# A change to a kernel

A Trainium2 kernel in raw Bass. Each change is traced through the code before it is run; then its result is given, and at the end why.

## The inputs

From the reference program:

~~~python
D_MODEL = 1024
BATCH = 1
SEQ = 256
DEPTH = 2
CHUNK = 64
Q_BLOCK = 128
HEAD_DIM = 64
H_SPARSE = 8
H_FOX = 8
H_IDX = 8
D_IDX = 64
TOPK_MAX = 256
ROPE_THETA = 500000.0
ROT_DIM = HEAD_DIM // 4
ROT_DIM_IDX = D_IDX // 4
D_FF = 2816
CONV_W = 3
N_BRANCH = 2
EPS = 1e-6
NEG_INF = -1e30
W_SPARSE = H_SPARSE * HEAD_DIM
W_FOX = H_FOX * HEAD_DIM
IN_SPLITS = (W_SPARSE, HEAD_DIM, HEAD_DIM, H_IDX * D_IDX, D_IDX, H_IDX,
             W_FOX, W_FOX, W_FOX, H_FOX, N_BRANCH * D_MODEL)
N_IN = W_SPARSE + 2 * HEAD_DIM + H_IDX * D_IDX + D_IDX + H_IDX + 3 * W_FOX + H_FOX + N_BRANCH * D_MODEL
N_BRANCH_2 = 5
BRANCH_W = D_MODEL // 4
HG_HEADS = 4
HG_DK = BRANCH_W // HG_HEADS
HG_CHUNK = 64
CONF_K = 31
SC_K = 3
AT_HEADS = 4
AT_KV_HEADS = 2
AT_HD = BRANCH_W // AT_HEADS
AT_BLOCK = 128
AT_WINDOW = 128
REL_BUCKETS = 32
REL_MAX_DIST = 128
MEM_LEN = 256
MEM_HEADS = 4
MEM_HD = BRANCH_W // MEM_HEADS
IN_WIDTH = sum(IN_COLS)
F32 = jnp.float32
_drawn_inputs = setup_inputs
def setup_inputs(seed=0):
    out = dict(first_inputs(seed))
    for name, value in second_inputs(seed + 1).items():
        if name != "x":
            out[name + "_2"] = value
    return out
def setup_inputs(seed=0):
    import zlib
    import numpy as np
    out = dict(_drawn_inputs(seed))
    spreads = {}
    factors = {'conf_dw_b_2': 10.362,
     'conf_ln_b_2': 18.98,
     'attn_sink_2': 39.475,
     'mem_norm_2': 8.0,
     'hg_lb_logits_2': 7.636,
     'hg_onorm_2': 4.532,
     'conf_ln_g_2': 7.125,
     'rel_bias_2': 4.856}
    for name, (base, spread) in spreads.items():
        noise = np.random.default_rng([zlib.crc32(name.encode()), seed]).standard_normal(out[name].shape)
        drawn = base * np.exp(spread * noise) if base else spread * noise
        out[name] = jnp.asarray(drawn.astype(out[name].dtype))
    for name, factor in factors.items():
        out[name] = (out[name] * factor).astype(out[name].dtype)
    return out
~~~

## The kernel

This version passes the check below. Parts that the changes do not touch are left out, as marked.

~~~python
from contextlib import ExitStack
import numpy as np
import concourse.bass as bass
from concourse import mybir
F32 = mybir.dt.float32
F32R = mybir.dt.float32r
I32 = mybir.dt.int32
U8 = mybir.dt.uint8
ACT = mybir.ActivationFunctionType
ALU = mybir.AluOpType
AX_X = mybir.AxisListType.X
P = 128
S = 256
D = 1024
KD = D // P
NT = S // P
# ... lines 17 to 20 left out
DH = 64
# ... lines 22 to 35 left out
BUCKETS, MAX_DIST, WINDOW = 32, 128, 128
# ... lines 37 to 48 left out
        self.bank, self.free, self.taken, self.ready = n % BANKS, n // BANKS, n // BANKS + 1, None
class Step:
    def __init__(self, kind, subs, first, l=None, t=None, j=None, i=None, k=None, n=None, v=None, W=None,
                 H=None, q=None, a=None, hs=None, g=None, e=None, ps=None, psb=None, what=None, name=None,
# ... lines 53 to 57 left out
        self.kind, self.subs, self.first, self.upto = kind, subs, first, None
        self.l, self.t, self.j, self.i, self.k, self.n, self.v = l, t, j, i, k, n, v
        self.W, self.H, self.q, self.a, self.hs, self.g, self.e = W, H, q, a, hs, g, e
        self.ps, self.psb, self.what, self.name, self.src, self.after, self.prev = ps, psb, what, name, src, after, prev
        self.mode, self.hn, self.which, self.chunk, self.part, self.eng, self.nv = mode, hn, which, chunk, part, eng, nv
        self.np_, self.atts, self.pair, self.grp, self.turned, self.hp, self.slot = np_, atts, pair, grp, turned, hp, slot
        self.values, self.norms, self.tp, self.pvs, self.base, self.br, self.other = values, norms, tp, pvs, base, br, other
        self.scale, self.lag, self.dir, self.prevn, self.k0, self.k1, self.ys = scale, lag, dir, prevn, k0, k1, ys
        self.gate, self.sc_taken, self.last_ready, self.group, self.early = gate, sc_taken, last_ready, group, early
class Plan:
    def __init__(self):
        self.steps, self.chunks, self.blocks = [], [], []
# ... lines 70 to 84 left out
        b.ready = self.n_ready
# ... lines 86 to 105 left out
        for st in steps:
            st.group = steps
        return steps
    def add(self, kind, subs=(), **more):
        st = Step(kind, list(subs), self.first, **more)
        if st.subs:
            for b, _ in st.subs:
                self.block_last[b] = st.last_ready
            b, o = st.subs[-1]
            self.first = b + 1 if o == SUB - 1 else b
        self.steps.append(st)
        return st
def tile_cols(name, lead, pieces, rows=D, row0=0):
    return [(name, lead, row0 + k * P, pieces) for k in range(rows // P)]
def plan():
# ... lines 121 to 123 left out
        return p.add(kind, subs=tile, ps=b, last_ready=b.ready, **more)
# ... lines 125 to 129 left out
        st = p.add("mod", chunk=len(p.chunks) - 1, l=l, g=g, part=part, ps=p.full_bank(),
                   n=p.count("mod_rows") if part == 3 else p.counts.get("mod_rows", 0), after=state["parts"])
# ... lines 132 to 149 left out
    def att(name, l, t, H, W, slot, after, values, mid=()):
        a = p.count("att")
        hs = p.count("att_heads", H)
        prev = state.get(("L", slot))
        for hp in range(H // 2):
            b = p.full_bank()
            p.add("lg", name=name, l=l, t=t, hp=hp, H=H, W=W, slot=slot, a=a, hs=hs, ps=b, prev=prev,
                  after=after if hp == 0 else [])
            if mid and mid[hp]:
                mid[hp]()
        p.add("ex", name=name, l=l, t=t, H=H, W=W, slot=slot, a=a, hs=hs)
        return dict(name=name, l=l, t=t, H=H, W=W, slot=slot, a=a, hs=hs, values=values)
    def att_out(c, mid=None):
        mid = list(mid or [])
        H = c["H"]
        norms = p.counts["norm"]
        tps = []
        def tp(hp):
            b = p.full_bank()
            n = p.count("tp")
            tps.append(p.add("tp", hp=hp, ps=b, n=n, **c))
            state[("L", c["slot"])] = b
        def pv(hp):
            p.add("pv", hp=hp, norms=norms, after=c["values"] if hp == 0 else [], n=p.count("pv"), tp=tps[hp], **c)
        tp(0)
        for hp in range(1, H // 2):
            tp(hp)
            if mid:
                mid.pop(0)()
            pv(hp - 1)
        if mid:
            mid.pop(0)()
        pv(H // 2 - 1)
        for f in mid:
            f()
        p.add("no", pvs=p.counts["pv"], **c)
# ... lines 186 to 189 left out
    def stats(after, src, tiles=None):
# ... lines 191 to 206 left out
    def norm(kind, after, src, i=None, rooted=False, mods=False, **more):
# ... lines 208 to 224 left out
        more = dict(v=p.count("mod_v"), eng="vector") if by_vector else dict(ps=p.full_bank())
# ... lines 226 to 229 left out
    one = first_mod(1, 1, True)
# ... lines 231 to 245 left out
    for l in range(L1):
# ... lines 247 to 262 left out
        ev = pair("tm", c1, what="c1", q=0)
        if l == 0:
            p.together(firsts.pop("tm"))
        ev = ev + pair("tm", qi[0:2], what="qi", q=0)
# ... lines 267 to 270 left out
        ev = ev + pair("tm", qi[2:4], what="qi", q=1)
        if l == 0:
            p.add("setup")
        def bias(h):
# ... lines 275 to 292 left out
        turned_a = [p.add("tr", grp=1, j=j, n=min(2, 5 - j), ps=p.full_bank(), l=l).ps for j in (0, 2, 4)]
# ... lines 294 to 316 left out
        def gate():
# ... lines 318 to 325 left out
        def choosing():
            choose()
            gate()
        choose()
        f0 = att("fox", l, 0, 8, P, 0, qk, v_taken, [choosing, choosing, choosing, None])
# ... lines 331 to 339 stand in the diff
        ots.append(att_turn(f1, 4))
        att_out(s1, [gate, gate])
        ots.append(att_turn(s0, 0))
        gate()
        ots.append(att_turn(s1, 0))
        gate()
        for q in range(4):
            ya = p.matrix([tile_cols("w_branch_a", l, [(P * (2 * q + i), P)], 512) for i in range(2)] +
                          [tile_cols("w_branch_b", l, [(P * (2 * q + i), P)], 512) for i in range(2)])
            for i in range(2):
                u = fm("y1", ya[i], j=2 * q + i, br=0, l=l, after=ots)
# ... lines 351 to 398 left out
def plan2(p, fm, plain, norm, stats, att, att_out, att_turn, x_stats):
# ... lines 400 to 420 left out
    kv_taken.append([st.ps for st in p.together([fm("p2", k1[j], what="mk", j=j, l=1, src="mem") for j in range(2)])])
# ... lines 422 to 431 left out
    def zend(l):
# ... lines 433 to 446 left out
        for half in range(2):
# ... lines 448 to 458 left out
    for l in range(L2):
# ... lines 460 to 469 left out
        for c, tiles in by_name:
# ... lines 471 to 484 left out
        a0 = att("mem", l, 0, 4, S, 0, mq + kv_taken[l], kv_taken[l])
# ... lines 486 to 490 left out
        for j in range(2):
            aq.append(fm("p2", t["aq"][j], what="aq", j=j, l=l, src="h").ps)
        conv()
        a1 = att("mem", l, 1, 4, S, 1, mq, [])
        ak = []
        for j in range(2):
            ak.append(fm("p2", t["ak"][j], what="ak", j=j, l=l, src="h").ps)
        conv()
        av = token_tiles(t["av"], 1, what="av", l=l, src="h")
# ... lines 500 to 512 stand in the diff
        att_out(w0, [filled(lambda j=j: svu.append(fm("sv", t["sv"][j], j=j, l=l, after=[scu[j].ps]).ps), j == 0)
                     for j in range(2)])
        p.add("sconv", l=l, after=svu + [u.ps for u in sbu])
# ... lines 516 to 518 left out
        att_out(w1, [lambda: z("sc", l, t["sz"], [()] * 2, 0.5)])
# ... lines 520 to 522 left out
        zend(l)
# ... lines 524 to 530 left out
        p.add("hgscan", l=l)
# ... lines 532 to 534 left out
            def add():
                st = p.add("hgs", l=l, v=v, e=[p.full_bank() for _ in range(2)], after=[])
                sc_taken.extend(st.e)
            return add
        def hgd(v):
            return lambda: p.add("hgd", l=l, v=v, n=p.count("hgd"))
        def hgm(v):
# ... lines 542 to 547 stand in the diff
            p.add("hgo", l=l, ps=b, after=hv, sc_taken=sc_taken)
        def hg_norm():
            p.add("hgn", l=l, ps=p.full_bank(), n=p.count("hgn"))
        steps = [[] for _ in range(16)]
        begin = (0, 1, 3, 4, 6, 7, 9, 10)
        for i, v in zip(begin, range(7, -1, -1)):
            steps[i].append(hgd(v))
            steps[i + 1].insert(0, hgm(v))
        steps[0].append(lambda: p.add("hgs", l=l, v=-1, e=[p.full_bank() for _ in range(2)], after=hq))
        for i, v in zip(begin, range(7, -1, -1)):
# ... lines 558 to 564 stand in the diff
        gates("sc", l)
        gates("at", l)
        gates("mem", l)
        z("cf", l, two("w_in_2", l, OFF2["cz"]), [()] * 2, 0.25)
        zend(l)
        gates("cf", l)
        z("hg", l, two("w_in_2", l, OFF2["hz"]), [()] * 2, 0.5)
        zend(l)
        gates("hg", l)
        p.add("m2end", l=l)
# ... lines 575 to 592 left out
    for st in p.steps:
        first_ones = st.kind == "mod" and st.g == 0 and st.part == 3 or st.kind == "norm"
        st.upto = min(st.first + SPLIT, len(p.blocks)) - 1 if begun else 1 if first_ones else -1
# ... lines 596 to 602 left out
    place = {c: i for i, c in enumerate(order)}
    p.chunks = [p.chunks[c] for c in order]
    p.block_chunk = [place[c] for c in p.block_chunk]
    for st in p.steps:
# ... lines 607 to 610 left out
    at, n = {}, 0
    def put(name, width):
        nonlocal n
        at[name] = (n, n + width)
# ... lines 615 to 642 left out
    at, n = {}, 0
# ... lines 644 to 646 left out
        at[name] = (n, n + width)
        n += width
    return at, n
CO, N_CO = const_layout()
def t5_bucket_of(rel):
    half = BUCKETS // 2
# ... lines 653 to 658 left out
    return ret + np.where(n < exact, n, np.minimum(large, half - 1))
def constants():
# ... lines 661 to 665 left out
    put("blocks", (i[:, None] // DH == i[None, :] // DH))
    put("upto", (i[:, None] <= i[None, :]))
    put("one", 1.0)
    put("eps", EPS)
    put("causal", np.where(i[None, :] <= i[:, None], 0.0, NEG))
    put("inv_freq", (np.float32(500000.0) ** (-np.arange(0, 16, 2, dtype=np.float32) / np.float32(16)))[None])
    sel = np.zeros((P, 2), np.float32)
    sel[:16, 0], sel[16:32, 1] = -1.0, 1.0
    put("sel_rhs", sel)
    lhs = np.zeros((P, 16), np.float32)
    for h in range(8):
        lhs[[16 + h, 24 + h], h] = 1.0
        lhs[[h, 8 + h], 8 + h] = 1.0
    put("sel_lhs", lhs)
    low = np.zeros((P, 1), np.float32)
    low[8:16], low[24:32] = -1.0, -1.0
    put("sel_lo", low)
    lev = np.zeros((P, 7, P), np.float32)
    for v in range(7):
        lev[:, v] = (i[:, None] >> (v + 1) == i[None, :] >> (v + 1)) & (i[:, None] >> v != i[None, :] >> v)
    rel = np.arange(512) - 255
    hot = np.zeros((BUCKETS, 512), np.float32)
    hot[t5_bucket_of(rel), np.arange(512)] = 1.0
    far = np.broadcast_to(np.where(np.abs(rel) <= WINDOW, 0.0, NEG).astype(np.float32), (P, 512))
# ... lines 690 to 696 left out
    for c, (kind, what) in enumerate(p.chunks):
# ... lines 698 to 756 left out
        self.engine, self.sem, self.n = engine, sem, 0
    def inc(self, ins):
        self.n += 1
        return ins.then_inc(self.sem, 1)
# ... lines 761 to 766 left out
def program(nc, weights, small, const, levels, buckets, far, x_t, mem_t, pos, scratch, mod_rows, out):
    p = schedule()
    ctx = ExitStack()
    with ctx:
        def sb(name, shape, dt=F32):
            return ctx.enter_context(nc.sbuf_tensor(name, shape, dt))
        def sem(name):
            return ctx.enter_context(nc.semaphore(name))
# ... lines 775 to 781 left out
        co = sb("co", [P, N_CO])
# ... lines 783 to 787 left out
        mean2 = sb("mean2", [P, S])
        guess = sb("guess", [P, S])
        rsq = sb("rsq", [P, S])
        trig = sb("trig", [P, 2, NT, 8])
# ... lines 792 to 796 left out
        def place(name, shape, off, dt=F32):
            size = int(np.prod(shape[1:])) * (1 if dt == U8 else 4)
            assert base + off + size <= end, (name, base + off + size - end)
# ... lines 800 to 806 stand in the diff
        wis = place("wis", [P, NT, 8], 10880)
# ... lines 808 to 814 stand in the diff
        qiT = place("qi_t", [P, 5, S], 15616)
        qaT = place("qa_t", [P, 5, S], 20736)
        selmask = place("selmask", [P, NT, S], 25856)
        Lb = [place("logits0", [P, 8, P], 27904), place("logits1", [P, 8, S], 32000)]
        rt = place("rope_tmp", [P, 4, NT, 10, 8], 32000)
        PT = place("probs_t", [P, 2, 512], 40192)
        otm = place("o_tm", [P, 2, 512], 44288)
        sig = place("sig", [P, 16, S], 48384)
# ... lines 823 to 831 stand in the diff
        QL = place("qf_lo", [P, 4, S], 64768, F32R)
        KL = place("kf_lo", [P, 4, S], 64768 + 4096, F32R)
# ... lines 834 to 881 left out
        bank = [ctx.enter_context(nc.psum_tensor(f"bank{b}", [P, 512], F32)) for b in range(BANKS)]
        sums = ctx.enter_context(nc.psum_tensor("sums", [P, 512], F32))
# ... lines 884 to 893 left out
        ready = sem("bank_ready")
# ... lines 895 to 949 left out
        y_hi = sem("y_hi_done")
# ... lines 951 to 956 stand in the diff
        ln_tanh = sem("conf_tanh_done")
# ... lines 958 to 978 left out
        blocks64, upto1 = cc("blocks"), co[:, CO["upto"][0]:CO["upto"][0] + 2 * P]
# ... lines 980 to 987 left out
        def wait_ready(engine, u):
            engine.wait_ge(ready, u.ready)
        def wait_taken(engine, u):
            engine.wait_ge(taken[u.bank], u.taken)
        def heads_q(st):
            t, W = st.t, st.W
            def half(h):
# ... lines 995 to 1067 left out
        def _(pe):
# ... lines 1069 to 1111 left out
            def token_major(st, hi, lo):
# ... lines 1113 to 1119 left out
                for k in range(KD):
# ... lines 1121 to 1128 left out
                    for m, o in zip(group, to):
                        s, q = m.pair % SPLIT, lo[:, k, m.t * P:m.t * P + P]
                        last = pe.matmul(o, q, WH[:, s:s + m.n, k, :], start=False, stop=(k == KD - 1))
                        if k == KD - 1:
                            last.then_inc(ready, 1)
            def bias(st):
                pe.wait_ge(rel_ready, 1)
                pe.matmul(claim(st.ps)[:], relr[:, st.hp, :], bkt[:], start=True, stop=True).then_inc(ready, 1)
# ... lines 1137 to 1151 left out
            def mod(st):
# ... lines 1153 to 1162 left out
                m.then_inc(ready, 1)
            def modred(st):
# ... lines 1165 to 1172 left out
                m.then_inc(ready, 1)
            def tr(st):
                to = claim(st.ps)
                pe.wait_ge(rope_done, 2 * st.l + st.grp + 1)
                for i in range(st.n):
                    for t in range(NT):
# ... lines 1179 to 1181 left out
                m.then_inc(ready, 1)
            def cum(st):
# ... lines 1184 to 1192 stand in the diff
                    for u in st.after:
                        wait_taken(pe, u)
                for e, h in enumerate(pair_heads(st.hp)):
                    half = slice(DH * (h % 2), DH * (h % 2) + DH)
                    m = pe.matmul(to[:, e * S:e * S + st.W], qiT[half, h // 2, st.t * P:st.t * P + P],
                                  qiT[half, 4, 0:st.W], start=True, stop=True)
                m.then_inc(ready, 1)
            def lg(st):
# ... lines 1201 to 1206 left out
                for e, h in enumerate(pair_heads(st.hp)):
                    o = to[:, e * S:e * S + st.W]
                    if st.name == "fox":
                        (qh, ql), (kh, kl) = q(h), k(h)
                        pe.matmul(o, qh, kh, start=True, stop=False)
                        pe.matmul(o, qh, kl, start=False, stop=False)
                        pe.matmul(o, ql, kh, start=False, stop=False)
                        m = pe.matmul(o, lhs32[:, h, st.t * P:st.t * P + P], rhs32[:, 0:st.W], start=False, stop=True)
                    else:
                        m = pe.matmul(o, q(h), k(h), start=True, stop=True)
                m.then_inc(ready, 1)
            def tp(st):
                to = claim(st.ps)
                nk = st.W // P
# ... lines 1221 to 1225 left out
                m.then_inc(ready, 1)
# ... lines 1227 to 1242 left out
            def ot(st):
# ... lines 1244 to 1247 left out
                m.then_inc(ready, 1)
# ... lines 1249 to 1274 left out
            def br(st):
# ... lines 1276 to 1278 left out
            def wo2(st):
                if tiles := tiles_of(st):
                    linear(tiles, YH, YL, 0, m2_lo if st.j == 0 else None, KD * st.l)
            def lnsum(st):
# ... lines 1283 to 1287 left out
            def hgs(st):
# ... lines 1289 to 1297 left out
                for e, u in enumerate(st.e):
                    to = claim(u)
                    half = slice(DH * e, DH * e + DH)
# ... lines 1301 to 1333 left out
        def _(act):
# ... lines 1335 to 1350 left out
            def bias(st):
# ... lines 1352 to 1374 left out
            def root(st):
                act.wait_ge(sums_ready, st.i + 1)
                act.activation(guess[:], sums[:, 0:S], ACT.Ln, scale=1.0 / D, bias=cc("eps")).then_inc(ln_done, 1)
                act.wait_ge(ln_done, st.i + 1)
                act.activation(guess[:], guess[:], ACT.Exp, scale=-0.5).then_inc(guess_done, 1)
# ... lines 1380 to 1397 left out
            def norm(st):
# ... lines 1399 to 1401 left out
                if st.hn is not None:
# ... lines 1403 to 1405 left out
                    for k in HI_ORDER:
# ... lines 1407 to 1411 left out
                        if k < KV and shift is not None:
                            act.activation(hi[:, k, :], v[:, k, :], ACT.Identity, bias=shift).then_inc(h_hi, 1)
                        else:
                            act.activation(hi[:, k, :], v[:, k, :], ACT.Copy).then_inc(h_hi, 1)
            def tm(st):
# ... lines 1417 to 1419 left out
                if st.what in ("qi", "qa"):
                    h = 4 * st.q + (10 if st.what == "qa" else 0)
                    m = act.activation(R[:, t, h:h + 4, :], f[:, 0:256].rearrange("p (h d) -> p h d", d=DH), ACT.Copy,
                                       scale=0.125 if st.what == "qa" else 1.0)
# ... lines 1424 to 1428 left out
                else:
# ... lines 1430 to 1432 left out
                    act.activation(Va[:, t, :], f[:, 2 * DH:3 * DH], ACT.Copy)
                    m = act.activation(wf[:, t, :], f[:, 3 * DH:3 * DH + 16], ACT.Copy)
                m.then_inc(taken[st.ps.bank], 1)
            def decay(st):
                act.wait_ge(f_abs, st.l + 1)
                act.activation(fln[:], fab[:], ACT.Exp, scale=-1.0).then_inc(f_exp, 1)
                act.wait_ge(f_exp, st.l + 1)
                act.activation(fln[:], fln[:], ACT.Ln, bias=1.0).then_inc(f_log, 1)
            def decay2(st):
# ... lines 1442 to 1449 stand in the diff
                if st.n >= 2:
                    act.wait_ge(scored, 2 * (st.n - 1))
                act.activation(relu[:, st.n % 2, :].rearrange("p (e w) -> p e w", e=2)[:, :, 0:st.W],
                               bank[st.ps.bank][:].rearrange("p (e w) -> p e w", e=2)[:, :, 0:st.W], ACT.Relu,
                               scale=0.125).then_inc(taken[st.ps.bank], 1)
# ... lines 1455 to 1460 left out
            def qkf(st):
                wait_ready(act, st.ps)
                to = QH if st.what == "q" else KH
                act.activation(to[:, st.j, :], bank[st.ps.bank][:, 0:S], ACT.Copy,
                               scale=0.125 if st.what == "q" else 1.0).then_inc(qk_hi, 1)
            def gate1(st):
# ... lines 1467 to 1471 left out
                act.activation(sig[:, st.j, :], bank[st.ps.bank][:, 0:S], ACT.Tanh,
                               scale=0.5).then_inc(taken[st.ps.bank], 1)
            def ex(st):
# ... lines 1475 to 1479 left out
                if st.name == "win":
# ... lines 1481 to 1483 left out
                    act.activation(v, v, ACT.Exp).then_inc(sink_exp, 1)
# ... lines 1485 to 1503 left out
            def m_high(l, j):
                act.wait_ge(y_sum, l * KD + j + 1)
                act.activation(MH[:, j, :], ysum[:, 4 + j % 2, :], ACT.Copy, scale=0.5).then_inc(m_hi, 1)
# ... lines 1507 to 1512 left out
            def up_tanh(prev):
                wait_taken(act, prev.ps)
                j = prev.j
                act.activation(th[:, j % 3, :], up_a[:, j % 3, :], ACT.Tanh, scale=0.5).then_inc(tanh_done, 1)
# ... lines 1517 to 1520 left out
            def up(st):
                for u, to, c in ((st.ps, up_a, st.j), (st.psb, up_b, KF + st.j)):
                    wait_ready(act, u)
                    act.activation(to[:, st.j % 3, :], bank[u.bank][:, 0:S], ACT.Identity,
                                   scale=ss(("conv_w", st.l, 2), c), bias=ss(("conv_b", st.l), c)).then_inc(tap, 1)
# ... lines 1526 to 1544 left out
            def p2(st):
# ... lines 1546 to 1549 left out
                act.activation(to, bank[st.ps.bank][:, 0:S], ACT.Copy,
                               scale=0.125 if st.what in ("mq", "aq") else 1.0).then_inc(taken[st.ps.bank], 1)
            def cb(st):
                wait_ready(act, st.ps)
                act.activation(cth[:, st.j, :], bank[st.ps.bank][:, 0:S], ACT.Tanh, scale=0.5).then_inc(
                    taken[st.ps.bank], 1)
            def hf(st):
                wait_ready(act, st.ps)
                act.activation(EX[:, st.dir, st.j, :], bank[st.ps.bank][:, 0:S], ACT.Exp,
                               scale=-1.0).then_inc(taken[st.ps.bank], 1)
# ... lines 1560 to 1562 left out
            def z(st):
                wait_ready(act, st.ps)
                act.activation(thz[:, st.n % 2, :], bank[st.ps.bank][:, 0:S], ACT.Tanh, scale=0.5).then_inc(z_tanh, 1)
                if st.lag:
                    z_hi(st.prev)
            def zend(st):
                z_hi(st.prev)
            def gate2(st):
# ... lines 1571 to 1573 left out
                act.activation(sig2[:, st.j % 4, :], bank[st.ps.bank][:, 0:S], ACT.Tanh,
                               scale=0.5).then_inc(taken[st.ps.bank], 1)
            def m2_high(l, j):
                act.wait_ge(macc_done, (l * GATED + GATED - 1) * KD + j + 1)
                act.activation(YH[:, j, :], macc[:, j, :], ACT.Copy, scale=0.5).then_inc(m2_hi, 1)
            def br(st):
                if st.i == GATED - 1 and st.j:
                    m2_high(st.l, st.j - 1)
            def m2end(st):
                m2_high(st.l, KD - 1)
            def wo2(st):
# ... lines 1585 to 1587 left out
                f = bank[st.ps.bank][:, 0:S]
                act.activation(hb[:, st.j, :], f, ACT.Square).then_inc(sq_done, 1)
# ... lines 1590 to 1603 stand in the diff
                act.wait_ge(f_ready, st.l + 1)
                act.activation(hk[:], EX[:], ACT.Ln, bias=1.0).then_inc(f_one, 1)
                act.wait_ge(f_one, st.l + 1)
                for i in range(4):
                    v = EX[:, i // 2, i % 2, :]
                    m = act.activation(v, v, ACT.Ln, bias=1.0, scale=lbv[:, st.l, i:i + 1])
                m.then_inc(f_ln, 1)
            def hgscan(st):
                act.wait_ge(f_diff, st.l + 1)
                act.activation(hk[:], EX[:], ACT.Exp).then_inc(f_val, 1)
            def hgd(st):
                act.wait_ge(e_diff, st.n + 1)
                e = EX[:].rearrange("p d g s -> p (d g s)").rearrange("p (b r h) -> p b r h", r=2, h=1 << st.v)
                act.activation(e[:, :, 0], e[:, :, 0], ACT.Exp, scale=-1.0)
                act.activation(e[:, :, 1], e[:, :, 1], ACT.Exp).then_inc(e_done, 1)
# ... lines 1619 to 1621 left out
            def hgn(st):
                wait_taken(act, st.ps)
                act.activation(hb[:, 6:8, :], hb[:, 4:6, :], ACT.Ln).then_inc(hg_log, 1)
                act.wait_ge(hg_log, st.l + 1)
                act.activation(hb[:, 6:8, :], hb[:, 6:8, :], ACT.Exp, scale=-0.5).then_inc(hg_guess, 1)
# ... lines 1627 to 1633 stand in the diff
                if late:
                    do[st.kind](st)
# ... lines 1636 to 1639 left out
        def _(ve):
# ... lines 1641 to 1646 left out
            def split_to(n):
                while split[0] <= n:
                    b = split[0]
                    if b % POOL_EVERY != POOL_EVERY - 1:
                        ve.wait_ge(w_hi, b + 1)
                        ve.tensor_tensor(WL[:, b % SPLIT], ring_half(b), WH[:, b % SPLIT].bitcast(F32),
                                         ALU.subtract).then_inc(w_lo_v, 1)
# ... lines 1654 to 1656 left out
            def step(ins):
                own.inc(ins)
                own.wait()
            def bounds():
# ... lines 1661 to 1664 left out
                tt(lbv[:, 5, :], lb[1], lbv[:, 6, :], ALU.subtract).then_inc(lb_diff, 1)
# ... lines 1666 to 1706 left out
            def bias(st):
# ... lines 1708 to 1740 left out
            def root(st):
# ... lines 1742 to 1748 left out
                ve.scalar_tensor_tensor(to[:], to[:], 1.5, guess[:], ALU.add, ALU.mult).then_inc(rsq_ready, 1)
# ... lines 1750 to 1756 left out
            def norm(st):
                if st.hn is not None:
# ... lines 1759 to 1761 left out
                    def part(k):
                        ve.wait_ge(h_hi, st.hn * KD + HI_ORDER.index(k) + 1)
                        shift = gain(k)[1]
                        if shift is None:
                            tt(lo[:, k, :], v[:, k, :], hi[:, k, :].bitcast(F32), ALU.subtract).then_inc(h_lo_v, 1)
                        else:
                            ve.scalar_tensor_tensor(lo[:, k, :], v[:, k, :], shift, hi[:, k, :].bitcast(F32), ALU.add,
                                                    ALU.subtract).then_inc(h_lo_v, 1)
# ... lines 1770 to 1786 left out
            def rope(st):
# ... lines 1788 to 1801 left out
                for t in range(NT):
                    own.inc(tt(R[:, t, hs, 0:8], rt[:, 0, t], rt[:, 1, t], ALU.subtract))
                    m = tt(R[:, t, hs, 8:16], rt[:, 2, t], rt[:, 3, t], ALU.add)
                    if t < NT - 1:
                        own.inc(m)
                m.then_inc(rope_done, 1)
            def decay(st):
                for u in st.after:
                    wait_taken(ve, u)
                own.inc(ve.tensor_scalar(wis[:], wf[:, :, 0:8], float(N_IDX ** -0.5), None, ALU.mult))
                step(tt(fx[:], wf[:, :, 8:16], sm[:, None, SM[("forget_bias", st.l)][0]:SM[("forget_bias", st.l)][1]]
# ... lines 1813 to 1818 stand in the diff
                    if r < 3:
                        own.inc(m)
                m.then_inc(decay_ready, 1)
            def decay2(st):
# ... lines 1823 to 1833 stand in the diff
                ve.sem_inc(bias_rows, 1)
            def qkf(st):
                if st.l == 0 and st.what == "q" and st.j == 0:
                    ve.wait_ge(line_out, 16)
                low, high, scale = (QL, QH, 0.125) if st.what == "q" else (KL, KH, 1.0)
                ve.wait_ge(qk_hi, 8 * st.l + (4 if st.what == "k" else 0) + st.j + 1)
                ve.scalar_tensor_tensor(low[:, st.j, :], bank[st.ps.bank][:, 0:S], scale, high[:, st.j, :].bitcast(F32),
                                        ALU.mult, ALU.subtract).then_inc(taken[st.ps.bank], 1)
# ... lines 1842 to 1852 left out
            def topk(st):
                W, t = st.W, st.t
# ... lines 1855 to 1871 left out
                ve.tensor_scalar(selmask[:, t, 0:W], work, -NEG, NEG, ALU.mult, ALU.add).then_inc(mask_ready, 1)
            def lg(st):
# ... lines 1874 to 1882 left out
                elif st.name == "win":
                    ve.wait_ge(bias_in, 16 * NT * (st.l + 1))
# ... lines 1885 to 1992 left out
            def sv(st):
# ... lines 1994 to 2001 left out
            def sconv(st):
# ... lines 2003 to 2015 left out
            def cb(st):
# ... lines 2017 to 2023 left out
            def cconv(st):
# ... lines 2025 to 2034 left out
            def cfin(st):
# ... lines 2036 to 2039 left out
            def lnsum(st):
# ... lines 2041 to 2048 left out
                    wait_taken(ve, st.ps)
                    own.wait()
# ... lines 2051 to 2056 stand in the diff
                step(ve.scalar_tensor_tensor(r, t, 1.5, g, ALU.add, ALU.mult))
            def lnend(st):
                ve.wait_ge(ln_guess, st.l + 1)
                newton(rsq[:], mean2[:], guess[:], rsq[:])
                for g in range(2):
                    own.inc(ve.scalar_tensor_tensor(cc_[:, g, :], cc_[:, g, :], ss(("lng", st.l), g), rsq[:], ALU.mult,
                                                    ALU.mult))
# ... lines 2064 to 2069 stand in the diff
            def hgf(st):
                for u in st.after:
                    wait_taken(ve, u)
                ve.tensor_scalar(EX[:], EX[:], 2.0 ** 63, None, ALU.min).then_inc(f_ready, 1)
            def hgscan(st):
                ve.wait_ge(f_ln, st.l + 1)
                tt(EX[:], EX[:], hk[:], ALU.subtract).then_inc(f_diff, 1)
# ... lines 2077 to 2134 left out
            def z_lo(prev):
                ve.wait_ge(y_hi, prev.n + 1)
                tt(YL[:, prev.slot, :], yv[:, prev.n % 2, :], YH[:, prev.slot, :].bitcast(F32),
                   ALU.subtract).then_inc(y_lo, 1)
# ... lines 2139 to 2150 left out
            def zend(st):
                z_lo(st.prev)
            def m2_low(l, j):
                ve.wait_ge(m2_hi, l * KD + j + 1)
                ve.scalar_tensor_tensor(YL[:, j, :], macc[:, j, :], 0.5, YH[:, j, :].bitcast(F32), ALU.mult,
                                        ALU.subtract).then_inc(m2_lo, 1)
            def br(st):
# ... lines 2158 to 2160 left out
                wait_taken(ve, st.gate)
                if st.i == 0:
# ... lines 2163 to 2165 left out
                    ve.sem_inc(macc_done, 1)
# ... lines 2167 to 2172 left out
            def m2end(st):
                m2_low(st.l, KD - 1)
            do = dict(setup_tables=setup_tables, setup=setup, bias=bias, vals=vals, mod=mod, modred=modred, modsum=modsum, root=root, norm=norm,
# ... lines 2176 to 2182 stand in the diff
                if late:
                    do[st.kind](st)
# ... lines 2185 to 2188 left out
        def _(po):
            own = Chain(po, gps)
            split = [0]
            def split_to(n):
                while split[0] <= n:
                    b = split[0]
                    if b % POOL_EVERY == POOL_EVERY - 1:
                        po.wait_ge(w_hi, b + 1)
                        po.tensor_tensor(WL[:, b % SPLIT], ring_half(b), WH[:, b % SPLIT].bitcast(F32),
                                         ALU.subtract).then_inc(w_lo_p, 1)
                    split[0] += 1
            def step(ins):
                own.inc(ins)
                own.wait()
            def norm(st):
# ... lines 2204 to 2215 left out
                for k in range(KV, KD):
                    po.wait_ge(h_hi, st.hn * KD + HI_ORDER.index(k) + 1)
                    po.tensor_tensor(lo[:, k, :], v[:, k, :], hi[:, k, :].bitcast(F32), ALU.subtract).then_inc(h_lo_p, 1)
# ... lines 2219 to 2241 left out
~~~

## The check

Each version is built for the chip and then run in the instruction-level simulator with its race detector on. The run must end, and the outputs must be finite and agree with the reference within bounds. A version can fail by a data race, a semaphore race, a deadlock, NaN or inf, wrong values, a read of memory that it has not written, or a refusal by the build. The simulator fills memory that was never written with NaN and refuses most reads of bytes that still belong to an earlier tile.

## Change 1, to the kernel above

~~~diff
--- before.py
+++ after.py
@@ -331,9 +331,9 @@
         f1 = att("fox", l, 1, 8, 2 * P, 1, qk, v_taken, [choosing, choosing, choosing, None])
         choose()
         att_out(f0, [choosing, gate])
+        s0 = att("sparse", l, 0, 8, P, 0, turned_a, ev[:2])
+        att_out(f1, [gate, choosing])
         choose(len(chosen))
-        s0 = att("sparse", l, 0, 8, P, 0, turned_a, ev[:2])
-        att_out(f1, [gate, gate])
         ots = [att_turn(f0, 4)]
         s1 = att("sparse", l, 1, 8, 2 * P, 1, turned_a, ev[:2])
         att_out(s0, [gate, gate])
@@ -500,13 +500,15 @@
         scs = []
         fills = [filled(lambda c=c, j=j: scs.append(fm("p2", t[c][j], what=c, j=j, l=l, src="h")), j == 0)
                  for c in ("sb", "sc") for j in range(2)]
-        att_out(a0, fills[:2])
+        att_out(a0, fills[:1])
         w0 = att("win", l, 0, 4, S, 0, aq + ak, av)
         conv()
+        fills[1]()
         o0 = att_turn(a0, 0)
-        att_out(a1, fills[2:])
+        att_out(a1, fills[2:3])
         w1 = att("win", l, 1, 4, S, 1, aq, av)
         conv()
+        fills[3]()
         o1 = att_turn(a1, 0)
         scu, sbu = scs[2:], scs[:2]
         svu = []
@@ -542,6 +544,8 @@
             return lambda: p.add("hgm", l=l, v=v, n=p.count("hgm"))
         def ln(i):
             return lambda: p.add("lnsum", l=l, i=i, ps=p.full_bank(), n=p.count("lnsum"))
+        def lnstep(kind):
+            return lambda: p.add(kind, l=l)
         def hg_out():
             b = p.full_bank()
             hgo[0] = b
@@ -558,7 +562,10 @@
             steps[i + 2].append(hgs(v))
         steps[2].append(ln(0))
         steps[5].append(ln(1))
-        steps[8].append(lambda: p.add("lnend", l=l))
+        steps[6].append(lnstep("lnguess"))
+        steps[8].append(lnstep("lnend"))
+        steps[9].append(lnstep("lntanh"))
+        steps[10].append(lnstep("lnlast"))
         steps[13].append(hg_out)
         steps[14].append(hg_norm)
         points.extend(steps)
@@ -800,7 +807,7 @@
             return nc.alloc_sbuf_tensor_at(name, shape, dt, offset=base + off)
         R = place("rot", [P, NT, 20, DH], 0)
         hb = place("h_val", [P, KD, S], 72960)
-        lhs32 = place("lhs32", [32, 8, S], 0, F32R)
+        lhs32 = place("lhs32", [64, 8, S], 0, F32R)
         OH = place("o_hi", [P, 8, S], 0, F32R)
         Va = place("v_a", [P, NT, DH], 10240)
         wf = place("w_f", [P, NT, 16], 10752)
@@ -808,7 +815,7 @@
         fx = place("fx", [P, NT, 8], 10944)
         fab = place("fab", [P, NT, 8], 11008)
         fln = place("fln", [P, NT, 8], 11072)
-        lf32 = place("lf32", [P, NT, 4, 8], 11136)
+        lf32 = place("lf32", [P, NT, 8, 8], 36864)
         top8 = place("top8", [P, 8], 11392)
         tcnt = place("tcnt", [P, 2], 11424)
         Vf = place("v_f", [P, NT, 512], 11520)
@@ -823,9 +830,9 @@
         relu = place("relu", [P, 2, 512], 48384 + 7 * 1024)
         score = place("score", [P, 2, S], 48384 + 11 * 1024)
         selw = place("selw", [P, 3, S], 48384 + 13 * 1024)
-        rhs32 = place("rhs32", [32, S], 8192, F32R)
-        cum_x = place("cum_parts", [32, S], 9216)
-        cum_h = place("cum_hi", [32, S], 44288, F32R)
+        rhs32 = place("rhs32", [64, S], 8192, F32R)
+        cum_x = place("cum_parts", [64, S], 9216)
+        cum_h = place("cum_hi", [64, S], 44288, F32R)
         OL = place("o_lo", [P, 8, S], 64768, F32R)
         QH = place("qf_hi", [P, 4, S], 72960, F32R)
         KH = place("kf_hi", [P, 4, S], 72960 + 4096, F32R)
@@ -951,6 +958,7 @@
         y_lo = sem("y_lo_done")
         conf_conv = sem("conf_conv_done")
         ln_sq = sem("conf_squares_done")
+        ln_mean = sem("conf_mean_square_ready")
         ln_log = sem("conf_log_done")
         ln_guess = sem("conf_guess_done")
         ln_n = sem("conf_normed")
@@ -1184,9 +1192,9 @@
                 to = claim(st.ps)
                 pe.wait_ge(decay_ready, st.l + 1)
                 lf = [lf32[:, t].rearrange("p r h -> p (r h)") for t in range(NT)]
-                pe.matmul(to[0:32, 0:P], lf[0], upto1[:, 0:P], start=True, stop=True)
-                pe.matmul(to[0:32, P:S], lf[0], upto1[:, P:2 * P], start=True, stop=False)
-                pe.matmul(to[0:32, P:S], lf[1], upto1[:, 0:P], start=False, stop=True).then_inc(ready, 1)
+                pe.matmul(to[0:64, 0:P], lf[0], upto1[:, 0:P], start=True, stop=True)
+                pe.matmul(to[0:64, P:S], lf[0], upto1[:, P:2 * P], start=True, stop=False)
+                pe.matmul(to[0:64, P:S], lf[1], upto1[:, 0:P], start=False, stop=True).then_inc(ready, 1)
             def idx(st):
                 to = claim(st.ps)
                 if st.hp == 0 and st.t == 0:
@@ -1442,8 +1450,8 @@
                 act.wait_ge(bias_rows, st.l + 1)
                 l0 = CO["sel_lhs"][0]
                 for h in range(8):
-                    m = act.activation(lhs32[:, h, :], cum_x[:], ACT.Identity, scale=co[0:32, l0 + h:l0 + h + 1],
-                                       bias=co[0:32, l0 + 8 + h:l0 + 9 + h])
+                    m = act.activation(lhs32[:, h, :], cum_x[:], ACT.Identity, scale=co[0:64, l0 + h:l0 + h + 1],
+                                       bias=co[0:64, l0 + 8 + h:l0 + 9 + h])
                 m.then_inc(bias32, 1)
             def idx(st):
                 wait_ready(act, st.ps)
@@ -1590,14 +1598,15 @@
                 act.activation(macc[:, st.j, :], f, ACT.Copy, scale=ss(("npost", st.l), st.j)).then_inc(
                     taken[st.ps.bank], 1)
             def lnsum(st):
-                wait_taken(act, st.ps)
                 if st.i == 0:
+                    wait_taken(act, st.ps)
                     act.activation(ctmp[:], cc_[:], ACT.Square).then_inc(ln_sq, 1)
-                else:
-                    act.activation(guess[:], mean2[:], ACT.Ln).then_inc(ln_log, 1)
-                    act.wait_ge(ln_log, st.l + 1)
-                    act.activation(guess[:], guess[:], ACT.Exp, scale=-0.5).then_inc(ln_guess, 1)
-            def lnend(st):
+            def lnguess(st):
+                act.wait_ge(ln_mean, st.l + 1)
+                act.activation(guess[:], mean2[:], ACT.Ln).then_inc(ln_log, 1)
+                act.wait_ge(ln_log, st.l + 1)
+                act.activation(guess[:], guess[:], ACT.Exp, scale=-0.5).then_inc(ln_guess, 1)
+            def lntanh(st):
                 act.wait_ge(ln_n, st.l + 1)
                 act.activation(ctmp[:], cc_[:], ACT.Tanh, scale=0.5).then_inc(ln_tanh, 1)
             def hgf(st):
@@ -1627,7 +1636,7 @@
             do = dict(setup=setup, bias=bias, mod=mod, modload=modload, stat=stat, root=root, norm=norm, tm=tm, decay=decay, idx=idx, tr=tr, decay2=decay2,
                       qkf=qkf, gate1=gate1,
                       ex=ex, tp=tp, ot=ot, y1=y1, wo1=wo1, up=up, upend=upend, load_bias=load_bias, p2=p2, cb=cb, hf=hf, z=z,
-                      zend=zend, gate2=gate2, br=br, m2end=m2end, wo2=wo2, lnsum=lnsum, lnend=lnend, hgf=hgf, hgscan=hgscan,
+                      zend=zend, gate2=gate2, br=br, m2end=m2end, wo2=wo2, lnsum=lnsum, lnguess=lnguess, lntanh=lntanh, hgf=hgf, hgscan=hgscan,
                       hgd=hgd, hgo=hgo, hgn=hgn)
             for st in p.steps:
                 late = st.kind in ("stat", "wo2") and (st.k or st.j or 0) >= KD - 2
@@ -1813,6 +1822,7 @@
                         .broadcast_to([P, NT, 8]), ALU.add))
                 ve.scalar_tensor_tensor(fab[:], fx[:], -1.0, fx[:], ALU.mult, ALU.max).then_inc(f_abs, 1)
             def lf(st):
+                own.inc(ve.memset(lf32[:, :, 4:8, :], 0.0))
                 ve.wait_ge(f_log, st.l + 1)
                 for r in range(4):
                     m = ve.scalar_tensor_tensor(lf32[:, :, r, :], fx[:], 0.0, fln[:], ALU.min, ALU.subtract)
@@ -1823,11 +1833,11 @@
                 wait_ready(ve, st.ps)
                 for u in st.turned:
                     wait_ready(ve, u)
-                f = bank[st.ps.bank][0:32, 0:S]
+                f = bank[st.ps.bank][0:64, 0:S]
                 s0, low = CO["sel_rhs"][0], CO["sel_lo"][0]
                 step(ve.tensor_copy(cum_h[:], f))
-                step(ve.scalar_tensor_tensor(cum_x[:], cum_h[:].bitcast(F32), co[0:32, low:low + 1], f, ALU.mult, ALU.add))
-                step(ve.tensor_scalar(rhs32[:], cum_x[:], co[0:32, s0:s0 + 1], co[0:32, s0 + 1:s0 + 2], ALU.mult,
+                step(ve.scalar_tensor_tensor(cum_x[:], cum_h[:].bitcast(F32), co[0:64, low:low + 1], f, ALU.mult, ALU.add))
+                step(ve.tensor_scalar(rhs32[:], cum_x[:], co[0:64, s0:s0 + 1], co[0:64, s0 + 1:s0 + 2], ALU.mult,
                                       ALU.add))
                 ve.sem_inc(taken[st.ps.bank], 1)
                 own.wait()
@@ -2051,6 +2061,7 @@
                 else:
                     ve.tensor_scalar(mean2[:], f, 1.0 / BW, EPS, ALU.mult, ALU.add).then_inc(taken[st.ps.bank], 1)
                     wait_taken(ve, st.ps)
+                    ve.sem_inc(ln_mean, 1)
             def newton(t, m, g, r):
                 step(tt(t, g, g, ALU.mult))
                 step(ve.scalar_tensor_tensor(t, t, -0.5, m, ALU.mult, ALU.mult))
@@ -2064,6 +2075,8 @@
                 own.wait()
                 own.inc(ve.tensor_scalar(cc_[:, 0, :], cc_[:, 0, :], ss(("lnb", st.l), 0), None, ALU.add))
                 ve.tensor_scalar(cc_[:, 1, :], cc_[:, 1, :], ss(("lnb", st.l), 1), None, ALU.add).then_inc(ln_n, 1)
+            def lnlast(st):
+                ve.wait_ge(ln_n, st.l + 1)
                 ve.wait_ge(ln_tanh, st.l + 1)
                 own.wait()
                 step(ve.scalar_tensor_tensor(cc_[:], ctmp[:], 1.0, cc_[:], ALU.add, ALU.mult))
@@ -2176,7 +2189,7 @@
                       rope=rope, decay=decay,
                       lf=lf, decay2=decay2, qkf=qkf,
                       idx=idx, topk=topk, lg=lg, ex=ex, tp=tp, no=no, ot=ot, y1=y1, wo1=wo1, dn=dn, up=up, upend=upend,
-                      sv=sv, sconv=sconv, cb=cb, cconv=cconv, cfin=cfin, lnsum=lnsum, lnend=lnend, hgf=hgf,
+                      sv=sv, sconv=sconv, cb=cb, cconv=cconv, cfin=cfin, lnsum=lnsum, lnend=lnend, lnlast=lnlast, hgf=hgf,
                       hgscan=hgscan, hgd=hgd, hgm=hgm, hgs=hgs, hgo=hgo, hgn=hgn, z=z, zend=zend, br=br, m2end=m2end)
             for st in p.steps:
                 late = st.kind in ("wo1", "dn") and st.j >= KD - 2
~~~

### Trace

1. The diff, in order.
- Branch-1 plan: `s0 = att("sparse", l, 0, ...)` and `att_out(f1, ...)` now precede `choose(len(chosen))`, and the second fill of `att_out(f1)` becomes `choosing`. This touches selmask, relu, score, selw and sig.
- Branch-2 plan: `fills[1]` and `fills[3]` leave `att_out` and run after `conv()`.
- New `lnstep`; kinds `lnguess`, `lnend`, `lntanh`, `lnlast` at points 6, 8, 9, 10.
- `lhs32`, `rhs32`, `cum_x`, `cum_h` grow from 32 to 64 partitions. `lf32` becomes [P, 2, 8, 8] and moves from 11136 to 36864.
- New semaphore `ln_mean`.
- `cum` writes `to[0:64]`; `decay2` on both engines uses 64 rows.
- ScalarE `lnsum` is split, and its `lnend` is renamed `lntanh`.
- VectorE `lf` gains a memset before its `f_log` wait. `lnsum` gains `sem_inc(ln_mean, 1)`, and `lnend` is cut in two.
- Both dispatch tables are updated.

2. Count of choose calls before `s0`. `choose()` gives 1, f0's three `choosing` give 4, f1's three give 7, `choose()` gives 8, and `att_out(f0, [choosing, gate])` gives 9. Eight index heads in pairs are 4 `idx` steps per tile. The bodies of `choose` and `chosen` are left out. With tile 0 first, tile 0's `topk` is likely already issued at the ninth call, and only the end of tile 1's `topk` remains. `s0` has t=0 and needs `selmask[:, 0]` only. The new `choosing` would take the tenth item, and `choose(len(chosen))` still empties the list before `s1`.

3. Does a gate overwrite data still in use? Each `sig` slot is 1024 bytes: relu covers slots 7 to 10, score 11 and 12, selw 13 to 15. Gates before `att_out(f1)` number 3+3+1+1 = 8, j = 0..7, in both versions. Then j = 8 is the plain gate, and j = 9 follows the last `choose`. Slots 8 and 9 are relu, whose `idx` users have likely all been issued; `topk` data start at slot 11. The total is 8+2+6 = 16 in both versions, so no gate is lost.

4. Could the moved `topk` make a cycle? If ScalarE's `gate1` at j=7 waited for both masks, VectorE would have to pass `s0`'s `ex` before tile 1's `topk`, and that would hang. Likewise if VectorE's sparse `lg` waited on both masks. Those waits are in omitted lines (1467 to 1471 and 1874 to 1882). A `scored` wait at 7 and a per-tile mask wait would both be harmless. The printed lines show no cycle; this remains the open risk.

5. Logits slots. `s0` writes slot 0 after `att_out(f0)`, and `prev = state.get(("L", slot))` is the bank of f0's last `tp`. `s0` was already added before `att_out(f1)`, so attention numbering and its overlap with f1 do not change. `s1` reuses slot 1 after `att_out(f1)`.

6. Fills. `att_out` pops from `mid` only while it is non-empty, so one item is legal. Appends still run sb0, sb1, sc0, sc1: `fills[:1]`, `fills[1]`, `fills[2:3]`, `fills[3]`. Hence `scs[2:]` and `scs[:2]` keep their meaning, and each is filled before use.

7. The `lf32` bytes. Its size is 2·8·8·4 = 512, giving 36864..37376. `rope_tmp` takes 4·2·10·8·4 = 2560 bytes and ends at 34560, so it is clear. `logits1` is 32000..40192 and contains `lf32`. In one layer `lf` writes, `cum` reads, and `decay2` on VectorE waits `wait_ready(ve, st.ps)`. The f1 logits come later on that engine, so they land after the matmul's read. In layer 1, are the previous `s1` probabilities still being read? The preceding `decay` waits for `taken` of that layer's projections, which follow all earlier PE work. Other tensors placed in that range are in left-out lines.

8. The memset precedes the `f_log` wait, but that wait protects `fln`, not `lf32`. It writes rows 4..7 and the loop writes rows 0..3, so they are disjoint. It increments `own`, while the last row increments `decay_ready`. The Trainium skill's ScalarE/VectorE queues are strict FIFO, and PE's wait on the last VectorE write comes behind the memset, just as it comes behind rows 0..2. No later VectorE instruction reads `lf32`.

9. Rows 32..63. `lf[t]` is [128, 64], so `to[0:64]` is fully written; rows 32..63 are sums of zeros. The second `start=True` clears has-written bits for the bank's two quadrants, but columns 0..127 are already complete and the third matmul accumulates only on P:S, where the second set the bits. `cum_h` = 0 and `cum_x` = 0·0 + 0. `sel_rhs`, `sel_lhs` and `sel_lo` are built as P-row zero arrays with entries only below row 32, so `rhs32` = 0 and `lhs32` = 0 there. The fox term `lhs32[:, h, ...]` by `rhs32[:, 0:st.W]` contracts over 64 on both sides and adds exact zeros. No NaN enters, since every row is written first.

10. Do the added partitions overlap `rot`? `lhs32` 0..8192, `rhs32` ..9216 and `cum_x` ..10240 lie on R in partitions 32..63 also. VectorE waits for every `st.turned`, and ScalarE waits `bias_rows` behind that. The R transposes use all partitions, so the same waits cover the added rows. `cum_h` lies over `o_tm` at the same byte offset as earlier. Operands start at partition 0 and each is at most 64 rows, which is legal.

11. Layer-norm mean. VectorE `lnsum` i=1: the `mean2` write increments `taken`, `wait_taken(ve, st.ps)` waits for it, then `sem_inc(ln_mean, 1)`. The increment therefore follows the completed write. ScalarE `lnguess` waits `ln_mean >= l + 1`: 1 for l=0, 2 for l=1, one increment per layer from one engine. For i=1 ScalarE does nothing; for i=0 the old `wait_taken` stands ahead of the Square.

12. The remaining chain. `lnend` waits `ln_guess`, runs Newton, and scales with `own.inc` then `own.wait()`. The two shifts follow, the last with `ln_n`. `lntanh` waits `ln_n` before reading `cc_`. `lnlast` waits `ln_n`, `ln_tanh` and `own`, so both shifts and the tanh are visible before `cc_` is rewritten. Points 5, 6, 8, 9, 10 alternate VectorE, ScalarE, VectorE, ScalarE, VectorE: each wait points to an earlier step, so there is no cycle. `ctmp` now lives two points longer; the unseen `hgm` and `hgs` bodies could matter only if they borrowed it. `z("cf", ...)` comes after the points.

13. Names. `lnguess` and `lntanh` are in ScalarE's table; `lnend` and `lnlast` in VectorE's. `lnstep(kind)` binds its argument, so the lambdas do not share one kind.

14. Weighing. Nothing printed fails. The riskiest new access is `lf32` inside `logits1`, closed by `wait_ready(ve, st.ps)` in `decay2`. The leading doubt is a hidden mask wait that would hang with tile 1's `topk` delayed; an unseen overlay at 36864 is second. The exact gate counts fit the reordering, so the forecast is a pass.

Verdict before the run: it passes the check (chance of passing: 77 in 100).

### Result

The version failed with a data race.

~~~text
PsumBankConflict: PSUM bank conflict (core 0): PE WRITE(bank4) and the earlier PE WRITE(bank4) both use PSUM bank 4, partitions 0-31, and nothing orders them: the earlier instruction is PE instruction #698 and engine PE is only synchronized with PE instructions through #663. PSUM collision: two Tensor Engine matmuls from different row tiles (stationary operands at SBUF partitions 64 and 0, tiling mode 64x128) write the same PSUM bank quadrant (partitions 0-127 and 0-127) without ordering. The PE array runs different row tiles of one tiling mode concurrently; on trn2 this is NRT error 1004 (PSUM_COLLISION) at 4 or more fp32 columns per matmul and silently wrong sums at 1-2 columns.
Prior Instruction I-1739 :  PE Matmult out=[dt.float32@bank4_set:[[512, 128], [1, 128]]] in=[dt.float32r@kf_hi_80_set+65536:[[1024, 64], [1, 128]], dt.float32r@qf_lo_81_set+65536:[[1024, 64], [1, 128]]] start_tensor_calc=False stop_tensor_calc=False tile_size=(64, 128) tile_position=(64, 0) 
Current Instruction I-1740 :  PE Matmult out=[dt.float32@bank4_set:[[512, 128], [1, 128]]] in=[dt.float32r@rhs32_75_set:[[256, 64], [1, 128]], dt.float32r@lhs32_51_set+256:[[2048, 64], [1, 128]]] start_tensor_calc=False stop_tensor_calc=True tile_size=(64, 128) tile_position=(0, 0) 
~~~

## Trying a fix

The message names two matmuls into bank4. I-1739 is `pe.matmul(o, ql, kh, ...)` with stationary rows at partition 64; I-1740 is the `lhs32` by `rhs32` product at partition 0, offset 256, so head 1. Odd heads start at `DH`. The change raised the second contraction from 32 to 64 rows, putting both in mode 64x128 but on row tiles 64 and 0. Queue order does not separate them. The printed `idx` reads make its pair share a row tile, likely because `pair_heads` keeps parity. The repair must put each head's decay product on that head's row tile. Returning to 32 rows would undo the widening, so the 64 rows are duplicated at partitions 64 to 127: `lf32`, `cum`, both `decay2` bodies, the selectors and the `lg` operands.

~~~diff
--- before.py
+++ after.py
@@ -679,4 +679,5 @@
     sel = np.zeros((P, 2), np.float32)
     sel[:16, 0], sel[16:32, 1] = -1.0, 1.0
+    sel[64:] = sel[:64]
     put("sel_rhs", sel)
     lhs = np.zeros((P, 16), np.float32)
@@ -684,7 +685,9 @@
         lhs[[16 + h, 24 + h], h] = 1.0
         lhs[[h, 8 + h], 8 + h] = 1.0
+    lhs[64:] = lhs[:64]
     put("sel_lhs", lhs)
     low = np.zeros((P, 1), np.float32)
     low[8:16], low[24:32] = -1.0, -1.0
+    low[64:] = low[:64]
     put("sel_lo", low)
     lev = np.zeros((P, 7, P), np.float32)
@@ -808,5 +811,5 @@
         R = place("rot", [P, NT, 20, DH], 0)
         hb = place("h_val", [P, KD, S], 72960)
-        lhs32 = place("lhs32", [64, 8, S], 0, F32R)
+        lhs32 = place("lhs32", [P, 8, S], 0, F32R)
         OH = place("o_hi", [P, 8, S], 0, F32R)
         Va = place("v_a", [P, NT, DH], 10240)
@@ -816,5 +819,5 @@
         fab = place("fab", [P, NT, 8], 11008)
         fln = place("fln", [P, NT, 8], 11072)
-        lf32 = place("lf32", [P, NT, 8, 8], 36864)
+        lf32 = place("lf32", [P, NT, 16, 8], 36864)
         top8 = place("top8", [P, 8], 11392)
         tcnt = place("tcnt", [P, 2], 11424)
@@ -831,7 +834,7 @@
         score = place("score", [P, 2, S], 48384 + 11 * 1024)
         selw = place("selw", [P, 3, S], 48384 + 13 * 1024)
-        rhs32 = place("rhs32", [64, S], 8192, F32R)
-        cum_x = place("cum_parts", [64, S], 9216)
-        cum_h = place("cum_hi", [64, S], 44288, F32R)
+        rhs32 = place("rhs32", [P, S], 8192, F32R)
+        cum_x = place("cum_parts", [P, S], 9216)
+        cum_h = place("cum_hi", [P, S], 44288, F32R)
         OL = place("o_lo", [P, 8, S], 64768, F32R)
         QH = place("qf_hi", [P, 4, S], 72960, F32R)
@@ -1193,7 +1196,7 @@
                 pe.wait_ge(decay_ready, st.l + 1)
                 lf = [lf32[:, t].rearrange("p r h -> p (r h)") for t in range(NT)]
-                pe.matmul(to[0:64, 0:P], lf[0], upto1[:, 0:P], start=True, stop=True)
-                pe.matmul(to[0:64, P:S], lf[0], upto1[:, P:2 * P], start=True, stop=False)
-                pe.matmul(to[0:64, P:S], lf[1], upto1[:, 0:P], start=False, stop=True).then_inc(ready, 1)
+                pe.matmul(to[:, 0:P], lf[0], upto1[:, 0:P], start=True, stop=True)
+                pe.matmul(to[:, P:S], lf[0], upto1[:, P:2 * P], start=True, stop=False)
+                pe.matmul(to[:, P:S], lf[1], upto1[:, 0:P], start=False, stop=True).then_inc(ready, 1)
             def idx(st):
                 to = claim(st.ps)
@@ -1220,5 +1223,7 @@
                         pe.matmul(o, qh, kl, start=False, stop=False)
                         pe.matmul(o, ql, kh, start=False, stop=False)
-                        m = pe.matmul(o, lhs32[:, h, st.t * P:st.t * P + P], rhs32[:, 0:st.W], start=False, stop=True)
+                        rows = slice(DH * (h % 2), DH * (h % 2) + DH)
+                        m = pe.matmul(o, lhs32[rows, h, st.t * P:st.t * P + P], rhs32[rows, 0:st.W], start=False,
+                                      stop=True)
                     else:
                         m = pe.matmul(o, q(h), k(h), start=True, stop=True)
@@ -1451,6 +1456,6 @@
                 l0 = CO["sel_lhs"][0]
                 for h in range(8):
-                    m = act.activation(lhs32[:, h, :], cum_x[:], ACT.Identity, scale=co[0:64, l0 + h:l0 + h + 1],
-                                       bias=co[0:64, l0 + 8 + h:l0 + 9 + h])
+                    m = act.activation(lhs32[:, h, :], cum_x[:], ACT.Identity, scale=co[:, l0 + h:l0 + h + 1],
+                                       bias=co[:, l0 + 8 + h:l0 + 9 + h])
                 m.then_inc(bias32, 1)
             def idx(st):
@@ -1824,8 +1829,9 @@
             def lf(st):
                 own.inc(ve.memset(lf32[:, :, 4:8, :], 0.0))
+                own.inc(ve.memset(lf32[:, :, 12:16, :], 0.0))
                 ve.wait_ge(f_log, st.l + 1)
-                for r in range(4):
+                for r in (0, 1, 2, 3, 8, 9, 10, 11):
                     m = ve.scalar_tensor_tensor(lf32[:, :, r, :], fx[:], 0.0, fln[:], ALU.min, ALU.subtract)
-                    if r < 3:
+                    if r < 11:
                         own.inc(m)
                 m.then_inc(decay_ready, 1)
@@ -1834,9 +1840,9 @@
                 for u in st.turned:
                     wait_ready(ve, u)
-                f = bank[st.ps.bank][0:64, 0:S]
+                f = bank[st.ps.bank][:, 0:S]
                 s0, low = CO["sel_rhs"][0], CO["sel_lo"][0]
                 step(ve.tensor_copy(cum_h[:], f))
-                step(ve.scalar_tensor_tensor(cum_x[:], cum_h[:].bitcast(F32), co[0:64, low:low + 1], f, ALU.mult, ALU.add))
-                step(ve.tensor_scalar(rhs32[:], cum_x[:], co[0:64, s0:s0 + 1], co[0:64, s0 + 1:s0 + 2], ALU.mult,
+                step(ve.scalar_tensor_tensor(cum_x[:], cum_h[:].bitcast(F32), co[:, low:low + 1], f, ALU.mult, ALU.add))
+                step(ve.tensor_scalar(rhs32[:], cum_x[:], co[:, s0:s0 + 1], co[:, s0 + 1:s0 + 2], ALU.mult,
                                       ALU.add))
                 ve.sem_inc(taken[st.ps.bank], 1)
~~~

Each fox head's four products now use one row tile, so queue order suffices, and the copied rows and selectors give odd heads the same terms. `lf32` grows to 1024 bytes, ending at 37888 inside `logits1`, clear of `rope_tmp`; partitions 64 to 127 of `rot` and `o_tm` are newly touched under the same waits. An unseen overlay, or a second fault hidden by the first such as the delayed `topk`, is the remaining risk. A pass is more likely than not. Chance of passing: 77 in 100.

The patched version passed the check.

The run confirms that keeping each head's decay product on its own row tile ends the collision; the patched version was not run on a chip. It cures the fault and adds no wait. It gives up no part of the change, at the price of 512 more bytes in `lf32`, a second memset and four more row writes. "The printed `idx` reads make its pair share a row tile" goes too far: that also needs `pair_heads`, which is left out, so it is a guess. "The repair must put each head's decay product on that head's row tile" is too strict: a wait that lets the earlier product finish first would also order the two writes. The patch also rests on left-out lines for where the other heads' `q(h)` and `k(h)` operands start; the message shows this for head 1 alone.

## Why change 1 failed

The deciding rule is in the Trainium skill's PSUM page: two matmuls from different row tiles of one tiling mode must not write one bank quadrant unordered. In the kernel before the change the `lhs32` by `rhs32` product contracted over 32 rows, so its tiling mode differed from that of the head products; that likely protected it.

A chip would be harmed: the page measured error 1004 at 4 or more fp32 columns per matmul, and these write 128.

The trace in hindsight. Step 10 closed the question with "Operands start at partition 0 and each is at most 64 rows, which is legal". It tested the operand alone, not against the three matmuls that write the same `o`. Step 9 likewise looked only at the sum ("contracts over 64 on both sides and adds exact zeros"). That is right arithmetically, but it says nothing of the row tiles inside one accumulation group.

The printed code pointed to the clash, though the lines that build the fox `q(h)` and `k(h)` are left out. `KL = place("kf_lo", [P, 4, S], ...)` packs eight heads of `DH = 64` two to a column block, and the index heads show the layout with `slice(DH * (h % 2), DH * (h % 2) + DH)`. Step 14's "Nothing printed fails" was therefore false, and it named the `lf32` overlay as the riskiest access instead. Its doubts about a mask wait and an unseen overlay did not come true; the patched version keeps both the order of `topk` and the 36864 placement, and passes.

To carry over. When a matmul's contraction height or start partition changes, write down the tiling mode and start partition of every matmul that can write the same bank quadrant with no wait or explicit drain between them, in the same accumulation group or not; here that means an even and an odd head. Equal modes with different row positions on one bank quadrant can collide unless a wait or an explicit drain orders them.
